# A change to a kernel

A Trainium2 kernel in raw Bass. Each change is traced through the code before it is run; then its result is given, and at the end why.

## The inputs

From the reference program:

~~~python
D_MODEL = 1024
BATCH = 1
SEQ = 256
DEPTH = 2
GRID_W = 64
CTX_LEN = 256
EPS = 1e-6
ROPE_THETA = 10000.0
Q_BLOCK = 128
FOURIER_WIDTH = D_MODEL // 4
FOURIER_GROUPS = 4
FOURIER_GROUP_DIM = FOURIER_WIDTH // FOURIER_GROUPS
DIFF_WIDTH = D_MODEL - FOURIER_WIDTH
DIFF_HEAD_DIM = 64
DIFF_V_DIM = 2 * DIFF_HEAD_DIM
DIFF_HEADS = DIFF_WIDTH // DIFF_V_DIM
IN_WIDTH_EVEN = 3 * DIFF_WIDTH + FOURIER_WIDTH
ATTN_SCALE = DIFF_HEAD_DIM ** -0.5
LAMBDA_STD = 0.1
CONV_WIDTH = 31
D_FF = -(-8 * D_MODEL // (3 * 256)) * 256
N_A_LAYERS = DEPTH // 2
N_B_LAYERS = DEPTH - N_A_LAYERS
D_RNN = D_MODEL
RG_HEADS = 4
RG_BLOCK = D_RNN // RG_HEADS
CONV_W = 4
RG_C = 8.0
HEAD_DIM = 128
N_HEADS = D_MODEL // HEAD_DIM
D_ATT = N_HEADS * HEAD_DIM
MOBA_BLOCK = 256
MOBA_TOPK = 3
Q_CHUNK = 16
NEG_INF = -1e30
_drawn_inputs = setup_inputs
def setup_inputs(seed=0):
    out = dict(first_inputs(seed))
    for name, value in second_inputs(seed + 1).items():
        if name != "x":
            out[name + "_2"] = value
    return out
def setup_inputs(seed=0):
    import zlib
    import numpy as np
    out = dict(_drawn_inputs(seed))
    spreads = {}
    factors = {'ev_lambda_q2': 8.0,
     'od_pw1_b': 8.0,
     'od_dw_b': 6.042,
     'od_ln_g': 3.55,
     'od_ln_b': 7.726,
     'od_pw2_b': 5.187,
     'norm_g_2': 5.685,
     'rg_conv_b_2': 7.574,
     'rg_b_a_2': 8.0,
     'rg_b_x_2': 8.0,
     'kv_norm_g_2': 8.0,
     'kv_mod_b_2': 8.0,
     'final_norm_g_2': 2.795}
    for name, (base, spread) in spreads.items():
        noise = np.random.default_rng([zlib.crc32(name.encode()), seed]).standard_normal(out[name].shape)
        drawn = base * np.exp(spread * noise) if base else spread * noise
        out[name] = jnp.asarray(drawn.astype(out[name].dtype))
    for name, factor in factors.items():
        out[name] = (out[name] * factor).astype(out[name].dtype)
    return out
~~~

## The kernel

This version passes the check below. Parts that the changes do not touch are left out, as marked.

~~~python
from contextlib import ExitStack
import concourse.bass as bass
from concourse import mybir
F32 = mybir.dt.float32
R32 = mybir.dt.float32r
BF16 = mybir.dt.bfloat16
ALU = mybir.AluOpType
ACT = mybir.ActivationFunctionType
AX_X = mybir.AxisListType.X
P = 128
D = 1024
KT = D // P
S = 256
# ... lines 14 to 20 left out
CONV = 31
WAVE = 272
RG_CONV = 4
# ... lines 24 to 30 left out
FCH = D_FF // 256
# ... lines 32 to 37 stand in the diff
_n = 0
# ... lines 39 to 56 left out
WHOLE = {"ss": NT, "ms": 1, "rstd": 1, "xn": NT, "tr": 2 * KT, "full": KT, "hi": KT, "lo": KT}
SPLIT = {"full": KT, "hi": KT, "lo": KT}
# ... lines 59 to 70 stand in the diff
_seen = {}
# ... lines 72 to 85 left out
def at(base, i=None, step=0):
    return base if i is None else i * step + base
def build(nc, t_in, out):
    with ExitStack() as ctx:
        sems = {}
        def sem(name):
            if name not in sems:
                sems[name] = ctx.enter_context(nc.semaphore(name))
            return sems[name]
        def seen(kind, stage, n):
            return sem(kind), STEPS_BEFORE[kind, stage] + n
        ARENA = 16512
        def place(name, shape, offset, dtype=F32):
            return nc.alloc_sbuf_tensor_at(name, shape, dtype, offset=ARENA + offset)
        KB = 1024
# ... lines 101 to 105 left out
        BIG = 116 * KB
# ... lines 107 to 109 left out
        S1 = 188 * KB
        xn = place("xn", [P, NT, D], S1)
        xfull = place("xfull", [P, KT, S], BIG + 40 * KB)
        gate = place("gate", [P, D], 196 * KB)
        SMALL = [200 * KB]
# ... lines 115 to 122 left out
        ident = small("ident", [P, P])
        ones = small("ones", [P, P])
# ... lines 125 to 128 left out
        FOUR_G = SMALL[0]
        four_g = small("four_g", [P, 2, 2, P])
        tap_waves = place("tap_waves", [P, 320], FOUR_G)
        few_waves = place("few_waves", [P, NT, 64], FOUR_G + 1280)
        job_rows = small("job_rows", [P, 256])
# ... lines 134 to 136 left out
        b_col = small("b_col", [P, KT])
# ... lines 138 to 140 left out
        neg_half = small("neg_half", [P, 12])
        lam_tmp = small("lam_tmp", [P, 8])
        mx = small("mx", [P, 2, 2])
        nb = small("nb", [P, 2, 2])
# ... lines 145 to 150 stand in the diff
        ada_rows = place("ada_rows", [P, 2, 512], BIG + 8 * KB)
        silu_pad = place("silu_pad", [P, KT, 32], BIG + 12 * KB)
        ada_sel = place("ada_sel", [P, 4], BIG + 13 * KB)
        ctx_junk = place("ctx_junk", [P, NT, D], BIG + 18 * KB)
        lam_in = place("lam_in", [P, 4, 64], BIG + 16 * KB)
# ... lines 156 to 173 left out
        four_c = place("four_c", [P, 2, P], BIG + 26 * KB)
        four_w = place("four_w", [P, 2, P], BIG + 27 * KB)
# ... lines 176 to 183 left out
        waves = place("waves", [P, NT, 256], BIG + 10 * KB)
        back = place("back", [P, 3, S], BIG + 12 * KB)
# ... lines 186 to 188 left out
        taps = place("taps", [P, D], BIG + 27 * KB)
# ... lines 190 to 198 left out
        bias_gate = place("bias_gate", [P, D], BIG + 34 * KB)
        RUP = S + RG_CONV - 1
# ... lines 201 to 217 left out
        kv_full = place("kv_full", [P, KT, S], BIG + 40 * KB)
# ... lines 219 to 224 stand in the diff
        a_landed = [sem(f"a_landed{i}") for i in range(N_ALAND)]
        s_hi, s_lo, s_used = sem("w_hi"), sem("w_lo"), sem("w_used")
        s_step, s_sums, s_rows = sem("job_step"), sem("job_sums"), sem("job_rows")
        s_red, s_cols = sem("job_turned"), sem("job_cols")
        def kview(w, n=None):
            return w.rearrange("(k p) n -> p k n", p=P)
        def pc(name, k=0, n=1):
            return pcol[:, COL[name] + k:COL[name] + k + n]
        def mc(v, k=0, n=KT):
            return mcol[:, v * KT + k:v * KT + k + n]
        block = ctx.enter_context(nc.Block())
        @block.sync
        def _(sp):
# ... lines 238 to 315 left out
                sp.dma_start(out[0, t * P:(t + 1) * P, :], xn[:, t, :]).then_inc(sem("stored"), 16)
# ... lines 317 to 327 stand in the diff
            def pow_tiles(stage):
                for t in range(NT):
                    pool.wait_ge(*seen("ms", stage, t + 1))
                    pool.tensor_tensor(rstd[:, t:t + 1], ms[:, t:t + 1], neg_half[:, t:t + 1], ALU.pow).then_inc(sem("rstd"), 1)
            def load_job(q, w, col, units=range(4), i=None):
                for j in units:
                    a = 4 * q + j
                    if a >= N_ALAND:
# ... lines 336 to 341 stand in the diff
            pow_half("n_ctx", NT)
            for q in range(3):
                load_job(q, ada[0], (q + 2) * D, range(2))
                if q == 2:
                    pool.wait_ge(sem("rot"), 16)
                    pool.dma_start(dft[:, :, :], t_in["k_dft"].rearrange("(t p) n -> p t n", p=P)).then_inc(sem("dft_in"), 16)
                load_job(q, ada[0], (q + 2) * D, range(2, 4))
# ... lines 349 to 387 stand in the diff
            load_job(12, mod[0], 2 * D, range(2, 4))
# ... lines 389 to 397 stand in the diff
                pool.dma_start(rg_w[n][:, :, :, :], t_in[name][0].rearrange("h (k p) j -> p h k j", p=P)).then_inc(sem(f"rg_w{n}"), 16)
# ... lines 399 to 405 left out
            load_job(16, mod[1], D, range(2))
# ... lines 407 to 412 stand in the diff
            def split_hi(u, i=None):
# ... lines 414 to 416 left out
                act.wait_ge(landed[n % N_LAND], at(32 * (n // N_LAND + 1), i, 32))
                if u >= N_SPLIT:
                    act.wait_ge(s_used, at(u - N_SPLIT + 1, i, 6))
# ... lines 420 to 427 stand in the diff
                    act.activation(junk[:, t, :], src[:, t, :], ACT.Square,
                                   accum_out=ss[:, t:t + 1]).then_inc(sem("ss"), 1)
            def half_squares(stage, residual_steps, ns=range(2 * NT), tiles_first=False):
                for n in ns:
                    t, c = (n // 2, n % 2) if tiles_first else (n % 2, n // 2)
                    act.wait_ge(sem("xres"), residual_steps + n + 1)
# ... lines 434 to 450 left out
            def gate_copy(stage, dst=None, b=4):
                dst = gate if dst is None else dst
                act.wait_ge(*seen("gmm", stage, 1))
                for h in range(2):
                    act.activation(dst[:, 512 * h:512 * h + 512], bank[b + h][:, :], ACT.Copy).then_inc(sem("gate"), 1)
# ... lines 456 to 464 left out
            def load_rows(g):
                r = 0
                for name, n in ROW_GROUPS[g]:
                    if name in ("mod_b_2_0", "mod_b_2_1"):
                        layer = int(name[-1])
# ... lines 470 to 475 left out
            act.dma_start(ident[:, :], t_in["k_ident"]).then_inc(sem("ident_in"), 16)
            load_rows(1)
# ... lines 478 to 497 stand in the diff
            act.activation(ada_rows[:, 1, :], bank[1][:, :], ACT.Copy).then_inc(sem("ada0_rows"), 1)
# ... lines 499 to 505 left out
                act.wait_ge(sem("turn"), n + 1)
# ... lines 507 to 517 left out
            for c in range(5):
# ... lines 519 to 536 left out
                if c >= 1:
# ... lines 538 to 543 stand in the diff
                        act.activation(k_ctx[:, t, :], bank[2 + t][:, :], ACT.Copy).then_inc(sem("in_act"), 1)
                if c == 3:
                    act.wait_ge(s_used, 8)
                    act.wait_ge(sem("turn"), 8)
                    for t in range(NT):
                        act.activation(k_ctx[:, t, 0:256], bank[2 + t][:, 0:256], ACT.Copy).then_inc(sem("in_act"), 1)
# ... lines 550 to 589 left out
            for f in range(2):
                act.wait_ge(sem("four_ft"), f + 1)
                act.activation(ftT[:, f, :], bank[f][:, :], ACT.Copy).then_inc(sem("four_fts"), 1)
            full_hi("sub", o_full, xT_hi, range(HEADS))
            act.wait_ge(sem("four_y"), 1)
            for f in range(2):
                act.activation(xT_hi[:, HEADS + f, :], bank[6][:, 256 * f:256 * f + 256], ACT.Copy).then_inc(sem("four_hi"), 1)
# ... lines 597 to 605 stand in the diff
# ... lines 606 to 610 left out
            def ffn(layer, loops, first_job):
# ... lines 612 to 625 left out
                done = 0
                for q, n in loops:
                    with act.Fori(0, n) as i:
                        for b in range(2):
# ... lines 630 to 634 left out
                            if b == 1:
                                job_copy(q, i)
                            split_hi(u + 4, i)
# ... lines 638 to 644 stand in the diff
                    gate_copy("final", bias_gate, 0)
                half_squares(after, steps, (2, 3)[:1 + layer], tiles_first=True)
            ffn(0, [(4, 5)], 4)
            def spectrum_out(c):
                act.wait_ge(sem("spec_mm"), c + 1)
                dst = spec[:, c, :] if c < 4 else few_spec[:, :]
# ... lines 651 to 657 left out
            tile_hi("n_pw1", xfull, xT_hi, BASE["pw1"] + 2, 4)
# ... lines 659 to 792 left out
            def gate_rows(c):
                act.wait_ge(s_used, base + 2 * c + 2)
                for t in range(NT):
                    act.activation(ag[:, t, 512 * (c - 2):512 * (c - 2) + 512], bank[t][:, :], ACT.Copy).then_inc(sem("att_in_rows"), 1)
# ... lines 797 to 827 left out
        def _(dve):
            count = [0]
            def link(ins):
                count[0] += 1
                ins.then_inc(sem("dve_chain"), 1)
                dve.wait_ge(sem("dve_chain"), count[0])
# ... lines 834 to 840 left out
            def job_units(q, units, i=None):
                c = 0 if JOBS[q] < V_MOD0 else 2
                for j in units:
                    dve.wait_ge(a_landed[j % 2], at(16 * (2 * q + j // 2 + 1), i, 32))
                    for e in range(2):
                        n = 2 * j + e
                        w = a_land[j % 2][:, e * D:e * D + D]
                        if n == 0:
                            if q >= 1:
                                dve.wait_ge(s_sums, at(q, i, 1))
                            ins = dve.tensor_scalar(job_sum[:, :], w, silu_c[:, c, n:n + 1], None, ALU.mult)
                        else:
                            dve.wait_ge(s_step, at(8 * q + n, i, 8))
                            ins = dve.scalar_tensor_tensor(out=job_sum[:, :], in0=w, scalar=silu_c[:, c, n:n + 1],
                                                           in1=job_sum[:, :], op0=ALU.mult, op1=ALU.add)
# ... lines 856 to 862 stand in the diff
                    dst = mcol[:, bass.ds(i * KT + v * KT, KT)]
                    bias = pcol[:, bass.ds(i * KT + (v * KT + (32 if v >= V_MOD0 else 0)), KT)]
                if q < 3:
                    dve.tensor_tensor(dst, COLS[:, 0:KT], bias, ALU.add).then_inc(s_cols, 1)
                    return
                turned = COLS[:, 0:256].rearrange("p (b g r) -> p g b r", b=2, g=4)[:, :, :, 0]
                dve.tensor_tensor(dst.rearrange("p (g b) -> p g b", g=4), turned, bias.rearrange("p (g b) -> p g b", g=4),
                                  ALU.add).then_inc(s_cols, 1)
# ... lines 871 to 894 left out
                    ins.then_inc(sem("full"), 1)
# ... lines 896 to 898 left out
            def gate_diag(stage, col, dst=None):
                g = (gate if dst is None else dst)[:, :].rearrange("p (k f) -> p k f", k=KT)
                dve.tensor_tensor(g, ident[:, :].unsqueeze(1).broadcast_to([P, KT, P]),
                                  col.unsqueeze(2).broadcast_to([P, KT, P]), ALU.mult).then_inc(sem("diag"), 1)
# ... lines 903 to 909 left out
                dve.tensor_tensor(x[:, t, cols], x[:, t, cols], part, ALU.add).then_inc(sem("xres"), 1)
# ... lines 911 to 942 left out
                                      a_col[:, k:k + 1], mc(shift, k, 1), ALU.mult, ALU.add).then_inc(sem("full"), 1)
# ... lines 944 to 969 left out
            full_lo("n_x", xfull, xT_hi, xT_lo, bank[4:8], lambda k: a_col[:, k:k + 1], lambda k: mc(0, k, 1))
# ... lines 971 to 977 stand in the diff
                dve.wait_ge(sem("cols_in"), 3)
                lam = pc("rg_lambda_2", 0, KT)
                link(dve.tensor_scalar(sp_c[:, 2, :], lam, -1.0, 0.0, ALU.mult, ALU.max))
                dve.scalar_tensor_tensor(out=sp_c[:, 0, :], in0=sp_c[:, 2, :], scalar=2.0, in1=lam,
                                         op0=ALU.mult, op1=ALU.add).then_inc(sem("sp_abs"), 1)
# ... lines 983 to 1029 left out
                    dve.wait_ge(sem("turn"), free)
# ... lines 1031 to 1053 left out
            job_units(0, (2,))
# ... lines 1055 to 1061 stand in the diff
            for n, (h, t) in enumerate(ITS):
# ... lines 1063 to 1094 left out
            for f in range(2):
# ... lines 1096 to 1104 stand in the diff
                if stage == "out":
# ... lines 1106 to 1112 stand in the diff
                residual(0, 1, 1, (s_used, BASE[stage] + 2))
# ... lines 1114 to 1123 left out
            def ffn(layer, loops, first_job, left):
# ... lines 1125 to 1136 left out
                if layer == 0:
                    job_units(3, (3,))
# ... lines 1139 to 1147 stand in the diff
                done = 0
                for q, n in loops:
                    with dve.Fori(0, n) as i:
                        for b in range(2):
# ... lines 1152 to 1161 left out
                            else:
# ... lines 1163 to 1165 left out
                                job_cols(q, i)
                                job_units(q + 1, (1,), i)
# ... lines 1168 to 1174 stand in the diff
                residual(*steps[1])
                tile_mean(("n_pw1", "n_final")[layer], 0, 2)
                if layer == 0:
                    tile_normed("n_pw1", 0)
                residual(*steps[2])
                return [steps[3]]
# ... lines 1181 to 1187 stand in the diff
                    dve.wait_ge(sem("pw1_u"), 2 * c)
                for t in range(NT):
                    dve.tensor_tensor(ag_tok[:, t, :], bank[2 * (c % 2) + t][:, :], pw1_bias[:, c, :], ALU.add).then_inc(sem("pw1_ag"), 1)
# ... lines 1191 to 1193 left out
                                      ALU.mult).then_inc(sem("pw1_u"), 1)
# ... lines 1195 to 1199 left out
                    dve.wait_ge(sem("conv_z"), 2 * c)
# ... lines 1201 to 1206 left out
                dve.tensor_tensor(z_re[:, cols], prod[:, 0:256], prod[:, 256:512], ALU.subtract).then_inc(sem("conv_z"), 1)
                dve.wait_ge(sem("conv_prod"), 3 * c + 3)
                dve.tensor_tensor(z_im[:, cols], cross[:, 0:256], cross[:, 256:512], ALU.add).then_inc(sem("conv_z"), 1)
            def few_times_taps(n, rows, after):
                dve.wait_ge(sem("few_mm"), n + 1)
                dve.wait_ge(sem("conv_z"), after)
# ... lines 1213 to 1253 left out
            for k in range(KT):
# ... lines 1255 to 1265 stand in the diff
            dve.wait_ge(*seen("gate", "final", 2))
# ... lines 1267 to 1269 left out
                    tile_mean("n_final", 1, 4)
                tile_normed("n_final", t)
# ... lines 1272 to 1327 left out
            for k in range(KT):
                dve.wait_ge(sem("rg_h"), k + 1)
                dve.wait_ge(*((sem("rg_g"), k // 2 + 1) if k < 4 else (sem("rg_turned"), 7 + (k - 4) // 2)))
                dve.tensor_tensor(y_full[:, k, :], uc[:, k, :], gT[:, k, :], ALU.mult).then_inc(sem("full"), 1)
                if k >= 1:
# ... lines 1333 to 1346 stand in the diff
                            lambda k: mc(V_MOD1, k, 1))
# ... lines 1348 to 1365 left out
            def a_out(n):
                h, t = A_ITS[n]
                b = n % 2
                dve.wait_ge(sem("a_pv"), n + 1)
# ... lines 1370 to 1376 stand in the diff
                    a_max(n + 1)
# ... lines 1378 to 1392 left out
            for k in range(KT):
# ... lines 1394 to 1400 stand in the diff
            tile_mean("n_last", 1, 4)
            dve.wait_ge(*seen("gate", "last", 2))
# ... lines 1403 to 1408 left out
        def _(pe):
# ... lines 1410 to 1428 left out
                        ins.then_inc(sem("part"), 1)
# ... lines 1430 to 1452 left out
            def gate_mm(stage, src=None, b=4):
                src = gate if src is None else src
                pe.wait_ge(*seen("diag", stage, 1))
                for h in range(2):
                    ins = pe.matmul(bank[b + h][:, :], ones[:, :], src[:, 512 * h:512 * h + 512], start=True, stop=True)
# ... lines 1458 to 1493 stand in the diff
                pe.transpose(dst[:, 0:n], prow[0:n, g, :], ident[0:n, 0:n]).then_inc(sem("prow_tr"), 1)
# ... lines 1495 to 1499 left out
            pe.wait_ge(sem("silu_pad"), 1)
# ... lines 1501 to 1534 left out
                        ins.then_inc(sem("turn"), 1)
# ... lines 1536 to 1539 left out
            for c in range(4):
                for side, (event, b) in enumerate(events[c]):
# ... lines 1542 to 1554 left out
                    if c == 1:
# ... lines 1556 to 1566 stand in the diff
                            ins = pe.matmul(bank[2][:, 256 * m + P * f:256 * m + P * f + P], four_c[:, m, :], four_w[:, f, :],
# ... lines 1568 to 1604 left out
            def late_value_products(src, j, ts=range(NT)):
                u = 8 + j
                unit_wait(u)
# ... lines 1608 to 1614 stand in the diff
# ... lines 1615 to 1619 left out
            for n in range(len(ITS)):
                if n + 2 < len(ITS):
# ... lines 1622 to 1628 stand in the diff
# ... lines 1629 to 1641 left out
                ins.then_inc(sem("four_ft"), 1)
# ... lines 1643 to 1655 left out
            def dense(stage, n_chunks, ready=None, after=None, before=None, parts=True, job=(), turn_banks=None,
                      norm_after=None, mid=None, within=None):
                for c in range(n_chunks):
# ... lines 1659 to 1676 left out
                    else:
                        for j in range(2):
                            unit_wait(u + j)
                            half(u + j, j, xT_hi, xT_lo, banks, s_used, ready if c == 0 else None,
                                 part=parts and n_chunks == 2)
                            if (c, j) == (0, 0) and mid is not None:
                                mid()
                            if within is not None:
# ... lines 1685 to 1691 stand in the diff
            dense("out", 2, "sub", mid=gate_mid("out"), norm_after="n_ffn0")
            def ffn(layer, loops, first_job):
# ... lines 1694 to 1712 left out
                            ins.then_inc(sem("part"), 1)
# ... lines 1714 to 1723 left out
# ... lines 1724 to 1730 stand in the diff
                done = 0
                for q, n in loops:
                    with pe.Fori(0, n) as i:
                        for b in range(2):
# ... lines 1735 to 1741 left out
                            if b == 1:
# ... lines 1743 to 1752 stand in the diff
# ... lines 1753 to 1762 left out
# ... lines 1763 to 1771 stand in the diff
# ... lines 1772 to 1781 left out
# ... lines 1782 to 1788 stand in the diff
# ... lines 1789 to 1801 left out
                pe.wait_ge(sem("conv_z"), 2 * c + 2)
# ... lines 1803 to 1843 left out
                    pe.wait_ge(sem("conv_z"), 6)
# ... lines 1845 to 1872 left out
            for c in range(4):
                if c == 0:
                    first_chunk("n_rg", BASE["rg_in"], AFTER_FFN)
                for j in range(2 if c else 0):
# ... lines 1877 to 1883 left out
                    if (c, j) == (1, 1):
                        job_sums(15)
# ... lines 1886 to 1892 stand in the diff
# ... lines 1893 to 1967 left out
# ... lines 1968 to 1974 stand in the diff
# ... lines 1975 to 1988 left out
def constants():
    import numpy as np
    ident = np.eye(P, dtype=np.float32)
    grid_w = 64
    inv = np.float32(10000.0) ** (-np.arange(0, 32, 2, dtype=np.float32) / np.float32(32))
    row = np.repeat(np.arange(S // grid_w, dtype=np.float32), grid_w)
# ... lines 1995 to 2014 left out
        rows = np.zeros((first.shape[0], 32))
        rows[:, 0:few.size], rows[:, 16:16 + few.size] = first, second
        return rows
    waves = np.concatenate([np.cos(angle(many, tok)), -np.sin(angle(many, tok))], axis=1).astype(np.float32)
    cos_f, sin_f = np.cos(angle(few, tok)), np.sin(angle(few, tok))
    few_waves = np.concatenate([packed(cos_f, -sin_f), packed(sin_f, cos_f)], axis=1).astype(np.float32)
    cos_t, sin_t = np.cos(angle(few, tap)), np.sin(angle(few, tap))
    tap_waves = np.concatenate([np.cos(angle(many, tap)), np.sin(angle(many, tap)), packed(cos_t, cos_t), packed(sin_t, sin_t)],
                               axis=1).astype(np.float32)
    times = np.where((np.arange(WAVE // 2 + 1) % (WAVE // 2)) == 0, 1.0, 2.0) / WAVE
    back = np.stack([(np.cos(angle(many, tok)) * times[many]).T, (-np.sin(angle(many, tok)) * times[many]).T,
                     np.tile(packed(cos_f * times[few], -sin_f * times[few]).T, (4, 1))]).astype(np.float32)
# ... lines 2027 to 2040 left out
~~~

## The check

Each version is built for the chip and then run in the instruction-level simulator with its race detector on. The run must end, and the outputs must be finite and agree with the reference within bounds. A version can fail by a data race, a semaphore race, a deadlock, NaN or inf, wrong values, a read of memory that it has not written, or a refusal by the build. The simulator fills memory that was never written with NaN and refuses most reads of bytes that still belong to an earlier tile. The race detector takes semaphore waits and drains, with what follows from them, as order. Queue order serves between TensorE's matmuls and transposes, except in the row-tile case below; on another engine it does not order a compute instruction's write after an earlier compute instruction's read, whatever the distance. It also counts as data races, when nothing orders them, two engines on one PSUM bank and 32-partition quadrant, reads included; two matmuls from different row tiles of one tiling mode into one bank and quadrant; and two Pool instructions in which different Q7 cores both read or both write the same 16 partitions, the cores being counted from each operand's start partition. A wait on an engine's compute instruction covers its earlier compute instructions. Most reads of SBUF or PSUM bytes last written under another tensor's name are refused, padding included.

## Change 1, to the kernel above

~~~diff
--- before.py
+++ after.py
@@ -32,6 +32,18 @@
 NEG = -1e30
 V_MOD0, V_KV, V_MOD1 = 12, 15, 17
 JOBS = list(range(2, 20))
+GATES = {0: "out", 3: "ffn0", 6: "pw2", 9: "ffn1", 12: "rg_out", 17: "att_out"}
+ROW_ONLY = (0, 3, 9, 17)
+SPREADS = ["out", "ffn0", "pw2", "pw2b", "ffn1", "rg_out", "att_out"]
+BIASES_IN = {0: 1, 3: 3, 6: 3, 9: 7, 12: 7, 17: 7}
+def gate_landed(name):
+    return 16 * SPREADS.index(name) + 16
+def rows_upto(q):
+    return sum(p not in (1, 2) for p in range(q + 1))
+def cols_upto(q):
+    return sum(p not in ROW_ONLY for p in range(q + 1))
+def turned_upto(q):
+    return sum(p not in ROW_ONLY and p > 2 for p in range(q + 1))
 STAGES = [("in", 10), ("out", 4), ("ffn0", 3 * FCH), ("pw1", 8), ("pw2", 4), ("ffn1", 3 * FCH),
           ("rg_in", 8), ("rg_out", 4), ("kv", 8), ("att_in", 8), ("att_out", 4)]
 BASE = {}
@@ -59,12 +71,12 @@
 TILED = {"ss": 2 * NT, "ms": NT, "rstd": NT, "xn": NT, "tr": NT * KT, "full": NT * KT, "hi": NT * KT, "lo": NT * KT}
 RESCALED = {"ss": 2 * NT, "ms": NT, "rstd": NT, "xn": NT}
 GATED = {"diag": 1, "gmm": 1, "gate": 2}
-PRODUCT = {**GATED, "part": 2}
+PRODUCT = {"part": 2}
 STEPS = [("n_x", WHOLE), ("n_ctx", WHOLE),
          ("sub", {"ss": 12, "ms": 1, "rstd": 1, "xn": NT, "tr": 2 * HEADS, "full": HEADS, "hi": HEADS, "lo": HEADS}),
-         ("out", PRODUCT), ("n_ffn0", TILED), ("ffn0", {**GATED, "part": 3}), ("n_pw1", TILED),
+         ("out", PRODUCT), ("n_ffn0", TILED), ("ffn0", {"part": 3}), ("n_pw1", TILED),
          ("ln", {"ms": 1, "rstd": 1, **SPLIT}), ("pw2", PRODUCT),
-         ("pw2b", GATED), ("n_ffn1", TILED), ("ffn1", {**GATED, "part": 3}), ("n_final", RESCALED), ("final", GATED),
+         ("n_ffn1", TILED), ("ffn1", {"part": 3}), ("n_final", RESCALED), ("final", GATED),
          ("n_rg", {**TILED, "ss": NT}), ("rg", SPLIT), ("rg_out", PRODUCT), ("n_kv", TILED), ("n_att", {"tr": 2 * KT, **SPLIT}),
          ("ao", {"tr": 2 * KT, "hi": KT, "lo": KT}), ("att_out", PRODUCT), ("n_last", RESCALED), ("last", GATED)]
 STEPS_BEFORE = {}
@@ -145,6 +157,11 @@
         esum = small("esum", [P, 2, 2])
         rsum = small("rsum", [P, 2, 2])
         sp_c = small("sp_c", [P, 8, KT])
+        kept_rows = place("kept_rows", [P, 5 * 256], BIG + 17 * KB)
+        row_bias = {0: place("row_bias0", [P, 256], S1 + 7 * KB), 3: place("row_bias3", [P, 256], BIG + 22 * KB),
+                    6: place("row_bias6", [P, 256], BIG + 23 * KB), 9: place("row_bias9", [P, 256], BIG + 22 * KB),
+                    12: place("row_bias12", [P, 256], BIG + 23 * KB), 17: place("row_bias17", [P, 256], FOUR_G + 1024)}
+        pw2b_rows = place("pw2b_rows", [P, 256], BIG + 17 * KB)
         prow = place("prow", [P, 3, P], 112 * KB)
         ctx_x = place("ctx_x", [P, NT, D], BIG)
         ctx_full = place("ctx_full", [P, KT, S], BIG)
@@ -219,6 +236,8 @@
         last_gate = place("last_gate", [P, D], BIG)
         tmp = place("tmp", [P, 2, 512], BIG + 9 * KB)
         sq_half = place("sq_half", [P, 2, 512], BIG + 13 * KB)
+        gate_dram = {name: nc.dram_tensor(f"gate_{name}", (1, D), F32, kind="Internal").ap()
+                     for name in (*GATES.values(), "pw2b")}
         bank = [ctx.enter_context(nc.psum_tensor(f"bank{i}", [P, 512], F32)) for i in range(8)]
         COLS = bank[7]
         landed = [sem(f"w_landed{i}") for i in range(N_LAND)]
@@ -317,11 +336,11 @@
             sp.wait_ge(sem("stored"), 16 * NT)
         @block.gpsimd
         def _(pool):
-            pool.memset(silu_pad[:, :, :], 0.0).then_inc(sem("silu_zero"), 1)
-            pool.memset(ones[:, :], 1.0).then_inc(sem("ones"), 1)
-            pool.memset(neg_half[:, :], -0.5).then_inc(sem("ones"), 1)
-            pool.memset(four_w[:, :, :], 0.0).then_inc(sem("four_zero"), 1)
-            pool.wait_ge(sem("ones"), 2)
+            pool.memset(silu_pad[:, :, :], 0.0).then_inc(sem("filled"), 1)
+            pool.memset(ones[:, :], 1.0).then_inc(sem("filled"), 1)
+            pool.memset(neg_half[:, :], -0.5).then_inc(sem("filled"), 1)
+            pool.memset(four_w[:, :, :], 0.0).then_inc(sem("filled"), 1)
+            pool.wait_ge(sem("filled"), 3)
             def pow_half(stage, n):
                 pool.wait_ge(*seen("ms", stage, 1))
                 pool.tensor_tensor(rstd[:, 0:n], ms[:, 0:n], neg_half[:, 0:n], ALU.pow).then_inc(sem("rstd"), 1)
@@ -336,6 +355,30 @@
                         pool.wait_ge(s_step, at(2 * (a - N_ALAND) + 2, i, 8))
                     pool.dma_start(a_land[j % 2][:, :].rearrange("p (k n) -> p k n", k=2),
                                    kview(w)[:, 2 * j:2 * j + 2, bass.ds(col, D)]).then_inc(a_landed[j % 2], 16)
+            def load_bias(q, src):
+                for g in range(4):
+                    pool.dma_start(row_bias[q][32 * g:32 * g + 32, :],
+                                   src[:, 256 * g:256 * g + 256].broadcast_to([32, 256])).then_inc(sem("row_bias_in"), 16)
+            def gate_rows(q):
+                pool.wait_ge(sem("row_bias_in"), 64 * BIASES_IN[q])
+                if q in (6, 12):
+                    pool.wait_ge(sem("rows_kept"), 5 * (q // 6))
+                    pool.wait_ge(s_cols, cols_upto(q + 2))
+                    src = kept_rows[:, 512:768]
+                else:
+                    pool.wait_ge(s_rows, rows_upto(q))
+                    src = job_rows[:, :]
+                pool.tensor_tensor(job_rows[:, :], src, row_bias[q][:, :], ALU.add).then_inc(sem("gate_rows"), 1)
+            def spread(rows, dst, name):
+                row = gate_dram[name]
+                for g in range(4):
+                    pool.dma_start(row[0:1, 256 * g:256 * g + 256], rows[32 * g:32 * g + 1, :]).then_inc(sem("gate_out"), 16)
+                pool.wait_ge(sem("gate_out"), 4 * gate_landed(name))
+                pool.dma_start(dst[:, :], row[0:1, :].broadcast_to([P, D])).then_inc(sem("gate_in"), 16)
+            def load_gate(q):
+                pool.wait_ge(sem("gate_rows"), SPREADS.index(GATES[q]) + 1)
+                spread(job_rows, gate, GATES[q])
+            ada_b, mod_b = t_in["ada_b"], t_in["mod_b_2"]
             ada = [t_in["ada_w"][n] for n in range(2)]
             mod = [t_in["mod_w_2"][n] for n in range(2)]
             pow_half("n_x", NT)
@@ -349,39 +392,68 @@
             load_job(3, ada[0], 5 * D, range(2))
             pool.wait_ge(sem("rot"), 16)
             pool.dma_start(mask[:, :], t_in["k_mask"]).then_inc(sem("mask_in"), 16)
+            pool.wait_ge(sem("turn"), 12)
+            load_bias(0, ada_b[0:1, 2 * D:3 * D])
+            gate_rows(0)
             pow_half("sub", 12)
+            pool.wait_ge(sem("four_ft"), 2)
+            load_gate(0)
             load_job(3, ada[0], 5 * D, range(2, 4))
             def zero_ffn():
                 pool.memset(zeros[:, :], 0.0).then_inc(sem("zeros"), 1)
             pow_tiles("n_ffn0")
             load_job(4, ada[1], 0, range(2))
             zero_ffn()
+            load_bias(3, ada_b[0:1, 5 * D:6 * D])
+            load_bias(6, ada_b[1:2, 2 * D:3 * D])
             pool.wait_ge(*seen("lo", "sub", HEADS))
             pool.wait_ge(sem("four_y"), 1)
-            pool.dma_start(taps[0:CONV, :], t_in["od_dw_w"][0]).then_inc(sem("taps_in"), 16)
-            pool.dma_start(tap_waves[0:CONV, :], t_in["k_tap_waves"]).then_inc(sem("taps_in"), 16)
-            pool.dma_start(few_waves[:, :, :], t_in["k_few_waves"].rearrange("(t p) n -> p t n", p=P)).then_inc(sem("taps_in"), 16)
+            pool.dma_start(taps[0:CONV, :], t_in["od_dw_w"][0]).then_inc(sem("conv_in"), 16)
+            pool.dma_start(tap_waves[0:CONV, :], t_in["k_tap_waves"]).then_inc(sem("conv_in"), 16)
+            pool.dma_start(few_waves[:, :, :], t_in["k_few_waves"].rearrange("(t p) n -> p t n", p=P)).then_inc(sem("conv_in"), 16)
             for h in range(2):
                 for c in range(4):
                     pool.dma_start(pw1_bias[:, c, 256 * h:256 * h + 256],
-                                   t_in["od_pw1_b"][0:1, D * h + 256 * c:D * h + 256 * c + 256].broadcast_to([P, 256])).then_inc(sem("pw1_bias_in"), 16)
+                                   t_in["od_pw1_b"][0:1, D * h + 256 * c:D * h + 256 * c + 256].broadcast_to([P, 256])).then_inc(sem("conv_in"), 16)
+            gate_rows(3)
+            pool.wait_ge(sem("xres"), 4)
+            load_gate(3)
             with pool.Fori(0, 5) as i:
                 load_job(4, ada[1], i * D, range(2, 4), i)
                 load_job(5, ada[1], i * D + D, range(2), i)
+            gate_rows(6)
             load_job(9, ada[1], 5 * D, range(2, 4))
             pow_tiles("n_pw1")
             pool.wait_ge(sem("xres"), 8)
             pool.wait_ge(*seen("ss", "n_pw1", 2 * NT))
-            pool.dma_start(waves[:, :, :], t_in["k_waves"].rearrange("(t p) n -> p t n", p=P)).then_inc(sem("waves_in"), 16)
-            pool.dma_start(back[:, :, :], t_in["k_back"].rearrange("c p n -> p c n")).then_inc(sem("waves_in"), 16)
+            pool.dma_start(waves[:, :, :], t_in["k_waves"].rearrange("(t p) n -> p t n", p=P)).then_inc(sem("conv_in"), 16)
+            pool.dma_start(back[:, :, :], t_in["k_back"].rearrange("c p n -> p c n")).then_inc(sem("conv_in"), 16)
+            pool.wait_ge(sem("pw1_u"), 8)
+            load_gate(6)
+            pool.wait_ge(sem("conv_z"), 8)
+            for g in range(4):
+                pool.dma_start(pw2b_rows[32 * g:32 * g + 32, :],
+                               t_in["od_pw2_b"][0:1, 256 * g:256 * g + 256].broadcast_to([32, 256])).then_inc(sem("row_bias_in"), 16)
             pow_half("ln", NT)
-            pool.wait_ge(*seen("gate", "pw2b", 2))
+            pool.wait_ge(sem("row_bias_in"), 64 * 4)
+            pool.tensor_tensor(pw2b_rows[:, :], pw2b_rows[:, :], job_rows[:, :], ALU.mult).then_inc(sem("gate_rows"), 1)
+            pool.wait_ge(*seen("full", "ln", KT))
+            pool.wait_ge(sem("gate_rows"), 4)
+            pool.wait_ge(sem("gate_in"), gate_landed("pw2"))
+            spread(pw2b_rows, bias_gate, "pw2b")
+            load_bias(9, ada_b[1:2, 5 * D:6 * D])
+            load_bias(12, mod_b[0:1, 2 * D:3 * D])
+            load_bias(17, mod_b[1:2, 2 * D:3 * D])
+            pool.wait_ge(sem("gate_in"), gate_landed("pw2b"))
             for n in range(2 * NT):
                 t, cols = n // 2, slice(512 * (n % 2), 512 * (n % 2) + 512)
                 pool.tensor_tensor(x[:, t, cols], x[:, t, cols], bias_gate[:, cols], ALU.add).then_inc(sem("x_bias"), 1)
             load_job(10, mod[0], 0, range(2))
             pow_tiles("n_ffn1")
             zero_ffn()
+            gate_rows(9)
+            pool.wait_ge(sem("xres"), 12)
+            load_gate(9)
             with pool.Fori(0, 2) as i:
                 load_job(10, mod[0], i * D, range(2, 4), i)
                 load_job(11, mod[0], i * D + D, range(2), i)
@@ -389,9 +461,11 @@
             for q in (13, 14):
                 load_job(q, t_in["kv_mod_w_2"], (q - 13) * D)
             load_job(15, mod[1], 0)
+            gate_rows(12)
             pow_tiles("n_final")
             pow_tiles("n_rg")
             pool.wait_ge(sem("xres"), 16)
+            load_gate(12)
             pool.memset(ru_pad[:, :, 0:RG_CONV - 1], 0.0).then_inc(sem("ru_zero"), 1)
             for n, name in enumerate(("rg_w_a_2", "rg_w_x_2")):
                 pool.wait_ge(s_step, 8 * 16 - 2 + 2 * n)
@@ -407,6 +481,9 @@
             pow_tiles("n_kv")
             load_job(16, mod[1], D, range(2, 4))
             load_job(17, mod[1], 2 * D)
+            gate_rows(17)
+            pool.wait_ge(sem("xres"), 20)
+            load_gate(17)
             pow_tiles("n_last")
         @block.scalar
         def _(act):
@@ -420,8 +497,14 @@
                 act.activation(w_hi[u % N_SPLIT][:, :], w_land[n % N_LAND][:, :], ACT.Copy).then_inc(s_hi, 1)
             def job_copy(q, i=None):
                 act.wait_ge(s_sums, at(q + 1, i, 1))
-                if q > 3:
-                    act.wait_ge(s_red, at(q - 3, i, 1))
+                if q >= 4:
+                    act.wait_ge(s_cols, at(cols_upto(q - 1), i, 1))
+                    done = GATES[max(p for p in GATES if p < q and (i is None or p != q))]
+                    act.wait_ge(sem("gate_in"), gate_landed(done))
+                elif q == 3:
+                    act.wait_ge(sem("gate_in"), gate_landed("out"))
+                if i is not None:
+                    act.activation(kept_rows[:, bass.ds(i * 256, 256)], COLS[:, 256:512], ACT.Copy).then_inc(sem("rows_kept"), 1)
                 act.activation(job_rows[:, :], COLS[:, 256:512], ACT.Copy).then_inc(s_rows, 1)
             def norm_square(stage, src, junk):
                 for t in range(NT):
@@ -478,20 +561,20 @@
             act.wait_ge(sem("cols_in"), 1)
             act.activation(silu_c[:, :, :], pcol[:, COL["c"]:COL["c"] + 24].rearrange("p (c k) -> p c k", c=3),
                            ACT.Silu).then_inc(sem("silu_c"), 1)
-            act.wait_ge(sem("silu_zero"), 1)
+            act.wait_ge(sem("filled"), 1)
             act.activation(silu_pad[:, :, 0:2], pcol[:, COL["c"]:COL["c"] + 16].rearrange("p (c k) -> p k c", c=2),
                            ACT.Silu).then_inc(sem("silu_pad"), 1)
             load_rows(2)
             act.dma_start(rope[:, :, :, :], t_in["k_rope"].rearrange("(t p) c d -> p t c d", p=P)).then_inc(sem("rope_in"), 16)
             act.wait_ge(sem("x_in"), 16)
             norm_square("n_x", x, xn)
-            act.dma_start(four_c[:, :, :], t_in["k_dft64"].rearrange("c p n -> p c n")).then_inc(sem("four_in"), 16)
-            act.wait_ge(sem("four_zero"), 1)
+            act.dma_start(four_c[:, :, :], t_in["k_dft64"].rearrange("c p n -> p c n")).then_inc(sem("consts_in"), 16)
+            act.wait_ge(sem("filled"), 4)
             for g in range(4):
                 r = 64 * (g % 2)
-                act.dma_start(four_w[r:r + 64, g // 2, r:r + 64], t_in["ev_fourier_w"][0, g]).then_inc(sem("four_in"), 16)
+                act.dma_start(four_w[r:r + 64, g // 2, r:r + 64], t_in["ev_fourier_w"][0, g]).then_inc(sem("consts_in"), 16)
             for n, name in enumerate(("ev_lambda_q1", "ev_lambda_k1", "ev_lambda_q2", "ev_lambda_k2")):
-                act.dma_start(lam_in[:, n, :], t_in[name][0:1, :].broadcast_to([P, 64])).then_inc(sem("lam_in"), 16)
+                act.dma_start(lam_in[:, n, :], t_in[name][0:1, :].broadcast_to([P, 64])).then_inc(sem("consts_in"), 16)
             act.wait_ge(sem("ada0_used"), ADA0 // 2)
             act.activation(ada_rows[:, 0, :], bank[0][:, :], ACT.Copy).then_inc(sem("ada0_rows"), 1)
             act.wait_ge(sem("ada0_used"), ADA0)
@@ -538,6 +621,8 @@
                     turns(c - 1)
                 if c in (2, 3):
                     split_hi(2 * c + 3)
+                if c == 3:
+                    job_copy(0)
                 if c == 2:
                     act.wait_ge(s_used, 6)
                     for t in range(NT):
@@ -597,9 +682,6 @@
             def dense_out(stage, after, residual_steps):
                 split_hi(BASE[stage] + 2)
                 split_hi(BASE[stage] + 3)
-                gate_copy(stage)
-                if stage == "pw2":
-                    gate_copy("pw2b", bias_gate, 6)
                 if stage == "att_out":
                     gate_copy("last", last_gate, 6)
                 split_hi(BASE[stage] + 4)
@@ -638,7 +720,6 @@
                             hidden_hi(c, i)
                     done += n
                 split_hi(base + 3 * FCH + 1)
-                gate_copy(f"ffn{layer}", b=0)
                 after, steps = ("n_pw1", "n_final")[layer], 4 + 8 * layer
                 half_squares(after, steps, (0, 1), tiles_first=True)
                 if layer == 1:
@@ -856,7 +937,7 @@
                         ins.then_inc(s_step, 1)
             def job_cols(q, i=None):
                 v = JOBS[q]
-                dve.wait_ge(*((s_sums, q + 1) if q < 3 else (s_red, at(q - 2, i, 1))))
+                dve.wait_ge(*((s_sums, q + 1) if q < 3 else (s_red, at(turned_upto(q), i, 1))))
                 if i is None:
                     dst, bias = mcol[:, v * KT:v * KT + KT], pcol[:, v * KT + (32 if v >= V_MOD0 else 0):][:, 0:KT]
                 else:
@@ -971,7 +1052,7 @@
             split_lo(1)
             def lambda_dots():
                 rows_turned(2, bank[3])
-                dve.wait_ge(sem("lam_in"), 64)
+                dve.wait_ge(sem("consts_in"), 144)
                 for n in range(2):
                     dve.tensor_tensor_reduce(lam_junk[:, n, :], lam_in[:, 2 * n, :], lam_in[:, 2 * n + 1, :], 1.0, 0.0,
                                              ALU.mult, ALU.add, lam_tmp[:, n:n + 1]).then_inc(sem("lam_dot"), 1)
@@ -1055,7 +1136,6 @@
             split_lo(8)
             job_units(0, (3,))
             take(3)
-            job_cols(0)
             split_lo(9)
             softplus_lambda()
             row_max(0)
@@ -1096,9 +1176,6 @@
                 dve.tensor_tensor(xT_lo[:, HEADS + f, :], bank[6][:, 256 * f:256 * f + 256],
                                   xT_hi[:, HEADS + f, :].bitcast(F32), ALU.subtract).then_inc(sem("four_lo"), 1)
             job_cols(2)
-            dve.wait_ge(s_cols, 3)
-            dve.wait_ge(sem("four_ft"), 2)
-            gate_diag("out", mc(2))
             def dense_residual(stage, after):
                 split_lo(BASE[stage] + 2)
                 split_lo(BASE[stage] + 3)
@@ -1106,7 +1183,7 @@
                     job_units(3, (0, 1))
                 if stage == "pw2":
                     job_units(9, (2, 3))
-                dve.wait_ge(*seen("gate", stage, 2))
+                dve.wait_ge(sem("gate_in"), gate_landed(stage))
                 if stage == "pw2":
                     dve.wait_ge(sem("x_bias"), 2 * NT)
                 residual(0, 0, 0, seen("part", stage, 1))
@@ -1139,9 +1216,6 @@
                 hidden(0)
                 split_lo(base + 3)
                 hidden_lo(0)
-                job_cols(first_job - 1)
-                dve.wait_ge(s_cols, first_job)
-                gate_diag(f"ffn{layer}", mc(6 * layer + 5))
                 if layer == 1:
                     gate_diag("final", pc("final_g", 0, KT), bias_gate)
                 job_units(first_job, range(2))
@@ -1168,7 +1242,7 @@
                     done += n
                 split_lo(base + 3 * FCH + 1)
                 name = f"ffn{layer}"
-                dve.wait_ge(*seen("gate", name, 2))
+                dve.wait_ge(sem("gate_in"), gate_landed(name))
                 steps = [(c, t, 2 + 2 * c + t, seen("part", name, 2 * t + c + 1) if (t, c) != (1, 1) else (s_used, base + 3 * FCH))
                          for t in range(NT) for c in range(2)]
                 residual(*steps[0])
@@ -1181,7 +1255,7 @@
             left = ffn(0, [(4, 5)], 4, left)
             mod_cols(pc("mix_norm_g", KT, KT), 7)
             tile_operand("n_pw1", xfull, xT_hi, xT_lo, 6, AFTER_FFN, left, BASE["pw1"] + 2)
-            dve.wait_ge(sem("pw1_bias_in"), 16 * 8)
+            dve.wait_ge(sem("conv_in"), 176)
             def glu(c):
                 dve.wait_ge(s_used, BASE["pw1"] + 2 * c + 2)
                 if c >= 1:
@@ -1255,11 +1329,6 @@
                 dve.wait_ge(*seen("hi", "ln", k + 1))
                 dve.tensor_tensor(xT_lo[:, k, :], xfull[:, k, :], xT_hi[:, k, :].bitcast(F32),
                                   ALU.subtract).then_inc(sem("lo"), 1)
-            gate_diag("pw2", mc(8))
-            link(dve.tensor_tensor(b_col[:, :], mc(8), pc("od_pw2_b", 0, KT), ALU.mult))
-            bg = bias_gate[:, :].rearrange("p (k f) -> p k f", k=KT)
-            dve.tensor_tensor(bg, ident[:, :].unsqueeze(1).broadcast_to([P, KT, P]),
-                              b_col[:, :].unsqueeze(2).broadcast_to([P, KT, P]), ALU.mult).then_inc(sem("diag"), 1)
             mod_cols(pc("ffn_norm_g", KT, KT), 10)
             left = dense_residual("pw2", "n_ffn1")
             left = ffn(1, [(10, 5)], 10, left)
@@ -1333,14 +1402,13 @@
                     rg_low(k - 1)
             rg_low(KT - 1)
             split_lo(base + 9)
-            gate_diag("rg_out", mc(V_MOD0 + 2))
             mod_cols(pc("kv_norm_g_2", 0, KT), V_KV + 1)
             left = dense_residual("rg_out", "n_kv")
             tile_operand("n_kv", kv_full, xT_hi, xT_lo, V_KV, AFTER_DENSE, left, BASE["kv"] + 2)
             for stage in ("kv", "att_in"):
                 if stage == "att_in":
                     job_cols(16)
-                    dve.wait_ge(s_cols, 17)
+                    dve.wait_ge(s_cols, cols_upto(16))
                     mod_cols(pc("norm_g_2", KT, KT), V_MOD1 + 1)
                     dve.wait_ge(s_used, BASE["att_in"])
                     full_lo("n_att", kv_full, xT_hi, xT_lo, bank[2:6], lambda k: a_col[:, k:k + 1],
@@ -1370,7 +1438,6 @@
                 dve.tensor_scalar(ao[:, t, h * P:h * P + P], bank[6 + b][:, 0:P], rsum[:, b, 0:1], None,
                                   ALU.mult).then_inc(sem("a_o"), 1)
             split_lo(BASE["att_in"] + 6)
-            job_cols(17)
             a_max(0)
             for n in range(len(A_ITS)):
                 if n + 1 < len(A_ITS):
@@ -1394,7 +1461,6 @@
                 dve.wait_ge(*seen("hi", "ao", k + 1))
                 dve.tensor_tensor(xT_lo[:, k, :], bank[4 + k // 2][:, 256 * (k % 2):256 * (k % 2) + 256],
                                   xT_hi[:, k, :].bitcast(F32), ALU.subtract).then_inc(sem("lo"), 1)
-            gate_diag("att_out", mc(V_MOD1 + 2))
             gate_diag("last", pc("final_norm_g_2", 0, KT), last_gate)
             left = dense_residual("att_out", "n_last")
             residual(*left[0])
@@ -1458,36 +1524,33 @@
                 ins.then_inc(sem("gmm"), 1)
             def gate_mid(stage):
                 def mid():
-                    gate_mm(stage)
                     if stage == "out":
                         pe.wait_ge(sem("four_lo"), 2)
-                    if stage == "pw2":
-                        gate_mm("pw2b", bias_gate, 6)
                     if stage == "att_out":
                         gate_mm("last", last_gate, 6)
                 return mid
             def job_reduce(q):
                 pe.wait_ge(s_step, 8 * q + 8)
-                if q >= 1:
-                    pe.wait_ge(s_cols, q)
+                pe.wait_ge(*((s_rows, 1) if q == 1 else (s_cols, cols_upto(q - 1))))
                 for k in range(KT):
                     ins = pe.matmul(COLS[:, k:k + 1], job_sum[:, k * P:k * P + P], ones[:, 0:1], start=True, stop=True)
                 ins.then_inc(s_sums, 1)
             def job_sums(q, i=None):
                 pe.wait_ge(s_step, at(8 * q + 8, i, 8))
                 if q >= 1:
-                    pe.wait_ge(s_cols, at(q, i, 1))
+                    pe.wait_ge(s_cols, at(cols_upto(q - 1), i, 1))
+                    pe.wait_ge(s_rows, at(rows_upto(q - 1), i, 1))
                 for g in range(4):
                     ins = pe.matmul(COLS[32 * g:32 * g + 32, 256:512], ones[:, 0:32], job_sum[:, 256 * g:256 * g + 256],
                                     start=True, stop=True)
                 ins.then_inc(s_sums, 1)
             def job_turn(q, i=None):
-                pe.wait_ge(s_rows, at(q - 2, i, 1))
+                pe.wait_ge(s_rows, at(rows_upto(q), i, 1))
                 for b in range(2):
                     ins = pe.transpose(COLS[:, P * b:P * b + P], job_rows[:, P * b:P * b + P], ident[:, :])
                 ins.then_inc(s_red, 1)
             pe.wait_ge(sem("ident_in"), 16)
-            pe.wait_ge(sem("ones"), 2)
+            pe.wait_ge(sem("filled"), 3)
             def turn_rows(g, dst):
                 pe.wait_ge(sem(f"prow{g}"), 16 * len(ROW_GROUPS[g]))
                 n = sum(k for _, k in ROW_GROUPS[g])
@@ -1556,11 +1619,11 @@
                         pe.wait_ge(*seen("full", "n_ctx", KT))
                     if c >= 1 and side == 0:
                         turn_heads(c - 1)
-                    if c >= 3 and side == 0:
-                        job_reduce(c - 3)
+                    if c == 3 and side == 0:
+                        job_sums(0)
                 if c == 0:
                     turn_rows(2, bank[3])
-                    pe.wait_ge(sem("four_in"), 16 * 5)
+                    pe.wait_ge(sem("consts_in"), 144)
                     pe.wait_ge(sem("ada0_cols"), 2)
                     for m in range(2):
                         for f in range(2):
@@ -1608,7 +1671,7 @@
                 hi, lo = (xT_hi, xT_lo) if src == 0 else (ctxT_hi, ctxT_lo)
                 return half(u, j, hi, lo, bank[6:8], s_used if src == 0 and 1 in ts else None, None, ts)
             pe.wait_ge(sem("turn_out"), 8)
-            pe.wait_ge(s_cols, 1)
+            pe.wait_ge(s_rows, 1)
             late_value_products(1, 0)
             pe.wait_ge(sem("rot"), 16)
             pe.wait_ge(sem("v_lat"), 2)
@@ -1622,7 +1685,7 @@
                     scores(n + 2)
                 turn_diff(n)
                 if n == 6:
-                    pe.wait_ge(s_cols, 2)
+                    pe.wait_ge(s_cols, cols_upto(1))
                 if n >= 1:
                     diff_v(n - 1)
                 if n == 0:
@@ -1685,7 +1748,7 @@
                                 within(c, j)
                             if (c, j) == job[:2]:
                                 job_sums(job[2])
-                            if job and (c, j) == (job[0], 1):
+                            if job and (c, j) == (job[0], 1) and job[2] not in GATES:
                                 job_turn(job[2])
                     if after is not None:
                         after(c)
@@ -1724,7 +1787,6 @@
                 first_chunk(f"n_ffn{layer}", base, AFTER_DENSE, True)
                 job_sums(first_job - 1)
                 turn_hidden(0)
-                job_turn(first_job - 1)
                 pe.wait_ge(sem("zeros"), layer + 1)
                 for n in range(4):
                     pe.matmul(bank[2 + n][:, :], zeros[0:1, 0:P], zeros[0:1, :], start=True, stop=False)
@@ -1743,10 +1805,8 @@
                                 job_turn(q, i)
                     done += n
                 pe.wait_ge(sem("hid"), 2 * (off + FCH))
-                gate_mm(f"ffn{layer}", b=0)
                 down(FCH - 1, base + 3 * FCH - 1, None, True)
                 if layer == 1:
-                    pe.wait_ge(*seen("gate", "ffn1", 2))
                     gate_mm("final", bias_gate, 0)
             ffn(0, [(4, 5)], 4)
             def turn_pair(stage, src, free):
@@ -1763,9 +1823,9 @@
                 return after
             def spectrum(c):
                 if c == 0:
-                    pe.wait_ge(sem("taps_in"), 48)
+                    pe.wait_ge(sem("conv_in"), 176)
                 if c == 1:
-                    pe.wait_ge(s_cols, 9)
+                    pe.wait_ge(s_cols, cols_upto(8))
                 if c >= 2:
                     pe.wait_ge(sem("spec_out"), c - 1)
                 if c < 4:
@@ -1782,7 +1842,7 @@
             def to_waves(c):
                 pe.wait_ge(sem("pw1_u"), 2 * c + 2)
                 if c == 0:
-                    pe.wait_ge(sem("waves_in"), 32)
+                    pe.wait_ge(sem("conv_in"), 208)
                 if c >= 2:
                     pe.wait_ge(sem("conv_z"), 2 * (c - 1))
                 for h in range(2):
@@ -1886,7 +1946,7 @@
                 turn_pair("rg_in", rg_tok, rg_free)(c)
                 if c == 1:
                     job_turn(15)
-                    pe.wait_ge(s_cols, 16)
+                    pe.wait_ge(s_cols, cols_upto(15))
                     rg_gate_mm(0)
                     rg_gate_mm(1)
             pe.wait_ge(sem("rg_in_tok"), 8)
@@ -1968,7 +2028,7 @@
             gate_group(0)
             gate_group(1)
             pe.wait_ge(sem("att_in_turned"), 4)
-            pe.wait_ge(s_cols, 18)
+            pe.wait_ge(s_rows, rows_upto(17))
             a_scores(0)
             a_scores(1)
             for g in range(2, 16):
~~~

### Trace

1. The hunks, in order.
- New tables: `GATES`, `ROW_ONLY`, `SPREADS`, `BIASES_IN`, and the count helpers.
- `STEPS` drops the diag/gmm/gate steps of all gates but `final` and `last`.
- New SBUF: `kept_rows` (BIG+17..22 KB), six `row_bias` tiles, `pw2b_rows`. New DRAM: `gate_dram`.
- Pool: `ones`, `silu_zero`, `four_zero` become `filled`. New `load_bias`, `gate_rows`, `spread`, `load_gate`. `taps_in`, `pw1_bias_in`, `waves_in` become `conv_in`.
- Act: `job_copy` gets new waits and the `kept_rows` copy. `four_in` and `lam_in` become `consts_in`. The gate copies go.
- DVE: waits on `gate_in`; most `gate_diag` and some `job_cols` calls go.
- PE: `job_sums(0)` replaces `job_reduce(0)`; row-only turns and the gate matmuls go; counts are rewritten.

2. Job counts. Row jobs are all but 1 and 2, so `rows_upto(0)=1`, `rows_upto(3)=2`, `rows_upto(9)=8`. Column jobs omit 0, 3, 9, 17, so `cols_upto(3)=2`, `cols_upto(8)=7`, `cols_upto(14)=12`, `cols_upto(16)=14`. In the first loop (q=4, five trips) `job_copy` waits `s_cols` 2, 4, 6 at i=0, 2, 4, one `job_cols` per trip. `turned_upto(4)=1`, then one more per trip; jobs 3 and 9 lose both their turn and their `job_cols`. The counts agree.

3. Kept rows. Job 6 is trip 2 of the loop at 4, and job 12 is trip 2 of the loop at 10. The copy writes `kept_rows[:, 512:768]` there, which is the source in `gate_rows(6)` and `gate_rows(12)`. Their waits, `rows_kept` 5 and 10, cover the whole loop. `s_cols` 7 and 12 put the last turn's read of `job_rows` before Pool overwrites it. This closes.

4. Can a later `job_copy` destroy the gate row? `job_copy(3)` waits `gate_in` 16, q=4 waits 32, 9 waits 48, 10 waits 80, 15 waits 96. Each gate's DRAM write and read-back is complete by then. After pw2 the product `pw2b_rows * job_rows` also reads the row. Job 9's sums are issued in ffn1 after its normalised first chunk, which follows the pw2 residual and hence `x_bias`, itself later in Pool's program behind a wait on `gate_in` 64. This closes too.

5. Deadlock over `gate_in`? For job 4, Pool needs `gate_rows(3)` (`s_rows` 2, from `job_copy(3)`) and `xres` 4, both before the loop. For job 10 it needs `s_rows` 8 and `xres` 12, before that loop. For job 15 it needs `xres` 16, from ffn1. Job 0's row comes from `job_copy(0)` in chunk 3, fed by `job_sums(0)` in that chunk. No cycle appears.

6. The DRAM round trip. Four stores add 64 to `gate_out`; the wait is `4 * gate_landed(name)`, i.e. 64, 128, 192 and so on. Only then is the broadcast load issued. The Trainium skill's DMA page requires waiting on the first DMA's completion before a dependent DMA, and this does so. Each `gate` overwrite waits for the previous residual's `xres`.

7. `row_bias_in`. Bias 0 gives 64 and is awaited. Biases 3 and 6 are issued together and the wait is 192, the whole group. The pw2b rows bring 256, awaited before 9, 12 and 17 are issued, whose wait is 448. No wait can be filled by a different group.

8. `row_bias0` at S1+7 KB is the last 256 columns of tile 1 of `xn`. The sub stage's 6 heads fill 768 columns of each tile of `o_tok`, which ends at S1+6 KB. `gate_rows(0)` also precedes `pow_half("sub")` on Pool. Full tenancy of the BIG region lies in omitted lines.

9. `filled`: one engine increments it in order; Act's waits of 1 and 4 and PE's wait of 3 take the memsets they need. `consts_in`: 5 × 16 + 4 × 16 = 144, and both waiters take the full 144. These close.

10. `conv_in`. Three tap/wave tables and eight `pw1_bias` DMAs give 11 × 16 = 176. `waves` and `back` add 32, giving 208. Both the DVE line `dve.wait_ge(sem("conv_in"), 176)` and `spectrum(0)` on PE wait for 176, while `to_waves(0)` waits for 208. Are the first eleven known to have landed before the last two are issued?

11. Pool between them: `gate_rows(3)` waits `row_bias_in` and `s_rows`; `load_gate(3)` waits `gate_rows` and `gate_out`; then come `s_step` waits, `gate_rows(6)`, `pow_tiles("n_pw1")`, `xres` 8 and `ss` of `n_pw1`. No printed Pool wait names `conv_in`. On DVE the eighth `xres` is the step `ffn` returns in `left`, passed to `tile_operand("n_pw1", ...)`, ahead of DVE's 176 wait. That wait therefore cannot hold back the waves DMAs.

12. Could PE's wait order them? `spectrum` is defined after `ffn(0, ...)`, and `xres` 8 needs `s_used` of ffn0. A possible route is `ss`: Act's last square of `n_pw1` would have to stand behind `spectrum_out(0)`, which waits `spec_mm`. Act's calls there, lines 651 to 657, are left out, so this route can be neither shown nor excluded.

13. Consequence without such a route. The skill's DMA page says the 16 engines post their increments independently, and warns that DMAs in flight sharing one semaphore can satisfy a wait before the earlier one has landed. If all thirteen were in flight together, one engine could have posted 13 increments while another had posted 9, so 176 could be reached with part of `taps` or `pw1_bias` missing. Before, 48, 128 and 32 were complete totals on separate semaphores. A time gap does not supply order.

14. The `final` gate matmuls on banks 0 and 1 lost `pe.wait_ge(*seen("gate", "ffn1", 2))`, whose gate copy no longer exists. `hid` at `2 * (off + FCH)` is awaited ahead of them. No printed fault follows.

15. Weighing. Row arithmetic, gate reuse and the DRAM trips hold in the printed lines. The one unclosed place is `conv_in` at 176: two later DMAs use the same semaphore, and no Pool wait before them names it. The omitted Act lines could order them. The likelier forecast is a semaphore race at that wait.

Verdict before the run: it fails with a semaphore race (chance of passing: 39 in 100).

### Result

The version failed with a data race.

~~~text
RaceCondition: Single-core race (core 0)
READ(mcol_73) without proper synchronization with prior op WRITE(mcol_73) which is DVE instruction #240, but this READ is only synchronized with DVE instructions through #235.
Prior Instruction I-2747 : DVE TensorTensor wait:S[job_sums]>=3 out=[dt.float32@mcol_73_set+32:[[160, 128], [1, 8]]] in=[dt.float32@bank7_set:[[512, 128], [1, 8]], dt.float32@pcol_72_set+32:[[384, 128], [1, 8]]] op=AluOpType.add  update:S[job_cols]++1
Current Instruction I-2748 : DVE TensorScalarPtr out=[dt.float32@a_col_82_set:[[8, 128], [1, 8]]] in=[dt.float32@mcol_73_set+32:[[160, 128], [1, 8]], 1, dt.float32@pcol_72_set+208:[[384, 128], [1, 8]]] op0=AluOpType.add reverse0=False op1=AluOpType.mult reverse1=False apply_transpose=False is_tensor_scalar_addr=False is_scalar_tensor_tensor=True is_tensor_tensor_scan=False negate_second_output=False  update:S[dve_chain]++1
~~~

## Trying a fix

The message says DVE instruction #240, I-2747, writes `mcol` columns 32 to 39, while I-2748 reads them with DVE synchronised only through #235. `JOBS[2]` is 4 and `KT` is 8, so the write is `job_cols(2)`; the read fills `a_col`. The old `dve.wait_ge(s_cols, 3)` stood between them. The change removed it with the gate diagonal, although it also ordered this pair. Job 0 no longer counts, so `cols_upto(2)` is 2, from jobs 1 and 2. The repair is that wait with the new count, directly after the producer. The other dropped `s_cols` waits served row-only jobs. Separately, steps 10 to 13 leave `conv_in` unclosed, with no Pool wait on it ahead of `waves` and `back`. Pool should wait for the first eleven totals before issuing those two.

~~~diff
--- before.py
+++ after.py
@@ -427,4 +427,5 @@
             pool.wait_ge(sem("xres"), 8)
             pool.wait_ge(*seen("ss", "n_pw1", 2 * NT))
+            pool.wait_ge(sem("conv_in"), 176)
             pool.dma_start(waves[:, :, :], t_in["k_waves"].rearrange("(t p) n -> p t n", p=P)).then_inc(sem("conv_in"), 16)
             pool.dma_start(back[:, :, :], t_in["k_back"].rearrange("c p n -> p c n")).then_inc(sem("conv_in"), 16)
@@ -1177,4 +1178,5 @@
                                   xT_hi[:, HEADS + f, :].bitcast(F32), ALU.subtract).then_inc(sem("four_lo"), 1)
             job_cols(2)
+            dve.wait_ge(s_cols, cols_upto(2))
             def dense_residual(stage, after):
                 split_lo(BASE[stage] + 2)
~~~

The DVE wait reaches 2 only when `job_cols(2)` has completed, so the read of `mcol` is ordered. Its two increments need nothing behind it, so no deadlock arises. Pool's wait depends only on eleven DMAs it has already issued; the later two then come after every increment that 176 counts. No semaphore or space is added. The remaining risk is a fault that the early stop hid, most likely in the tenancy of the BIG region, whose lines are partly left out. Chance of passing: 77 in 100.

The patched version passed the check.

The run confirms that the wait on `s_cols` cures the reported race, though the patched version was not run on a chip. It keeps all of the change. The Pool wait on `conv_in` is added ahead of `waves` and `back`. It holds those two DMAs until the first eleven have landed.

## Why change 1 failed

The rule is in the message and in the Trainium skill's VectorE page: the DRAIN does not make a same-engine read-after-write safe. One of the skill's measured cases is the tail of a just-written tile, about 32 bf16 columns, read stale with no semaphore; eight columns lie within such a tail. Before the change, the DVE wait for 3 protected the read. A chip would likely be harmed too; not run.

The trace in hindsight. No step visited the deleted `dve.wait_ge(s_cols, 3)`. Step 1 reduced the hunk to "most `gate_diag` and some `job_cols` calls go" and did not list the waits removed with them. Step 2 recounted `s_cols` for its helper values and closed with "The counts agree", without asking which DVE reads of `mcol` still wait on it. Step 14 did ask what a removed wait protected, but only for the `final` gate on PE. Step 15 therefore erred in calling `conv_in` the one unclosed place, and its forecast of a semaphore race named the wrong fault.

The printed diff showed the missing wait, though the read itself stands in lines left out. `job_cols(2)` stays, ends in `.then_inc(s_cols, 1)`, and now has no DVE wait directly after it. Its value still has to be read as columns, because job 2 is not in `ROW_ONLY`. The diff itself keeps the matching pair elsewhere: `job_cols(16)`, then `dve.wait_ge(s_cols, cols_upto(16))`, then `mod_cols`.

The `conv_in` suspicion of steps 10 to 13 is neither confirmed nor refuted by the printed runs. The failing run did not report it, and the patched version adds a Pool wait there, so its pass does not settle whether the left-out Act lines already ordered the DMAs.

To carry over. When a change deletes a consumer together with the wait before it, find every later access that relied on that wait, reads on the same engine included, since VectorE program order does not make a read after a write safe.
